# A change to a kernel

A Trainium2 kernel in raw Bass. Each change is traced through the code before it is run; then its result is given, and at the end why.

## The inputs

From the reference program:

~~~python
D_MODEL = 2048
BATCH = 1
SEQ = 512
DEPTH = 2
DEC_BATCH = 8
DEC_SEQ = 1
PAST_LEN = 4096
PAGE_SIZE = 128
HEAD_DIM = 128
H_HG = 4
H_ML = 6
H_RT = 6
W_HG = H_HG * HEAD_DIM
W_ML = H_ML * HEAD_DIM
W_RT = H_RT * HEAD_DIM
D_MIX = W_HG + W_ML + W_RT
CONV_W = 4
HG_CHUNK = 16
CHUNK = 64
ROPE_BASE = 10000.0
EPS = 1e-6
COL_SIZES = (W_HG, W_HG, W_HG,
             W_ML, W_ML, W_ML, H_ML, H_ML,
             W_RT, W_RT, W_RT,
             D_MIX)
N_IN = sum(COL_SIZES)
kernel_name = 'hymba_hgrn2_mlstm_retnet_step'
_drawn_inputs = setup_inputs
def setup_inputs(seed: int = 0) -> dict:
    key = jax.random.key(seed)
    ks = jax.random.split(key, 24)
    def nrm(k, shape, s):
        return s * jax.random.normal(k, shape, dtype=jnp.float32)
    return {
        'x_prompt': nrm(ks[0], (BATCH, SEQ, D_MODEL), 1.0),
        'x_sample': nrm(ks[1], (DEC_BATCH, DEC_SEQ, D_MODEL), 1.0),
        'state_hgrn': nrm(ks[2], (DEPTH, DEC_BATCH, H_HG, HEAD_DIM, HEAD_DIM), 0.5),
        'state_mlstm_C': nrm(ks[3], (DEPTH, DEC_BATCH, H_ML, HEAD_DIM, HEAD_DIM), 0.5),
        'state_mlstm_n': nrm(ks[4], (DEPTH, DEC_BATCH, H_ML, HEAD_DIM), 0.5),
        'state_mlstm_m': nrm(ks[5], (DEPTH, DEC_BATCH, H_ML), 1.0),
        'state_mlstm_conv': nrm(ks[6], (DEPTH, DEC_BATCH, CONV_W - 1, 2 * W_ML), 1.0),
        'state_ret': nrm(ks[7], (DEPTH, DEC_BATCH, H_RT, HEAD_DIM, HEAD_DIM), 0.5),
        'c_prompt': nrm(ks[8], (BATCH, D_MODEL), 1.0),
        'c_sample': nrm(ks[9], (DEC_BATCH, D_MODEL), 1.0),
        'g_norm': 1.0 + nrm(ks[10], (DEPTH, D_MODEL), 0.02),
        'w_ada': nrm(ks[11], (DEPTH, D_MODEL, 3 * D_MODEL), 0.5 * D_MODEL ** -0.5),
        'b_ada': nrm(ks[12], (DEPTH, 3 * D_MODEL), 0.02),
        'w_in': nrm(ks[13], (DEPTH, D_MODEL, N_IN), D_MODEL ** -0.5),
        'hgrn_lb': nrm(ks[14], (DEPTH, W_HG), 1.0),
        'mlstm_conv_w': nrm(ks[15], (DEPTH, CONV_W, 2 * W_ML), CONV_W ** -0.5),
        'mlstm_conv_b': nrm(ks[16], (DEPTH, 2 * W_ML), 0.02),
        'mlstm_b_i': nrm(ks[17], (DEPTH, H_ML), 0.1),
        'mlstm_b_f': jnp.linspace(3.0, 6.0, H_ML, dtype=jnp.float32)[None, :] + nrm(ks[18], (DEPTH, H_ML), 0.1),
        'mlstm_skip': 1.0 + nrm(ks[19], (DEPTH, W_ML), 0.02),
        'w_gn': 1.0 + nrm(ks[20], (DEPTH, D_MIX), 0.02),
        'w_out': nrm(ks[21], (DEPTH, D_MIX, D_MODEL), D_MIX ** -0.5),
        'g_final': 1.0 + nrm(ks[22], (D_MODEL,), 0.02),
    }
def setup_inputs(seed=0):
    import zlib
    import numpy as np
    out = dict(_drawn_inputs(seed))
    spreads = {}
    factors = {'mlstm_skip': 8.0, 'w_gn': 8.0, 'g_final': 2.826}
    for name, (base, spread) in spreads.items():
        noise = np.random.default_rng([zlib.crc32(name.encode()), seed]).standard_normal(out[name].shape)
        drawn = base * np.exp(spread * noise) if base else spread * noise
        out[name] = __import__('jax').numpy.asarray(drawn.astype(out[name].dtype))
    for name, factor in factors.items():
        out[name] = (out[name] * factor).astype(out[name].dtype)
    return out
~~~

## The kernel

This version passes the check below. Parts that the changes do not touch are left out, as marked.

~~~python
from contextlib import ExitStack
import numpy as np
import concourse.bass as bass
from concourse import mybir
F32 = mybir.dt.float32
F32R = mybir.dt.float32r
U8 = mybir.dt.uint8
ALU = mybir.AluOpType
ACT = mybir.ActivationFunctionType
P = 128
DEPTH, D, T, NS, HD = 2, 2048, 512, 8, 128
KB = D // P
TOK = T + NS
HALF = TOK // 2
QUART = TOK // 4
CH = 128
NC = T // CH
H_HG, H_ML, H_RT = 4, 6, 6
NH = H_HG + H_ML + H_RT
# ... lines 20 to 25 left out
CONV_W = 4
PAD = CONV_W - 1
# ... lines 28 to 30 left out
LEVELS = 7
ADA_N = 512
# ... lines 33 to 39 left out
FIRST_BLOCKS = ((0, 8), (8, 4), (12, 4))
# ... lines 41 to 53 left out
C_ID, C_NEG = 0, 128
C_SUM = 256
C_ONE = C_SUM + 9
C_PAIR = C_ONE + 128
N_CST = C_PAIR + 2
HC_D, HC_IN, HC_ST, HC_CD, HC_G = 0, 128, 640, 641, 645
N_HC = 653
GR = 98
KINDS = ["rt"] + ["hg"] * H_HG + ["ml"] * H_ML + ["rt"] * (H_RT - 1)
FIRST_ML = KINDS.index("ml")
# ... lines 64 to 104 left out
def program(nc, x_prompt, x_sample, st_hg, st_c, st_n, st_m, st_conv, st_rt, c_prompt, c_sample, g_norm,
# ... lines 106 to 108 left out
    with ExitStack() as ctx:
        def sb(name, *shape, dt=F32):
            return ctx.enter_context(nc.sbuf_tensor(name, list(shape), dt))
        def sem(name):
            return ctx.enter_context(nc.semaphore(name))
        pj = ctx.enter_context(nc.psum_tensor("pj", [P, 4, 512], F32))
        mx = ctx.enter_context(nc.psum_tensor("mx", [P, 4, 512], F32))
        cst = sb("cst", P, N_CST)
        lmask = sb("lmask", P, LEVELS * 128, dt=U8)
        with nc.sbuf_tensor("rows", [P, 2 * KB * TOK], F32) as rows_t:
# ... lines 119 to 125 left out
        xv = sb("xv", P, 2 * (PAD + TOK) + 3 * TOK)
        x0, x1 = xv[:, 0:PAD + TOK], xv[:, PAD + TOK:2 * (PAD + TOK)]
# ... lines 128 to 142 left out
        ss2 = sb("ss", P, 2, NS, HD)
        apart = sb("apart", P, 3, 4 * 32)
        ct = sb("ct", P, HD)
        big = lev[:, 4:6, :].rearrange("p a b -> p (a b)")
        r6, iw6 = (o[0:H_ML, n, 0:T] for n in (4, 5))
        levf = lev[:].rearrange("p a b -> p (a b)")
        q_pairs = levf[:, 0:2 * HD]
# ... lines 150 to 154 left out
        cvr = sb("cvr", NS * PAD, 2, HD)
        cvc = sb("cvc", P, 2, NS * PAD)
        cvo = sb("cvo", PAD + NS, 2, HD)
        sr = sb("sr", P, 3, HD)
        sw = sb("sw", P, HD)
        nr2 = sb("nr", P, 2, HD)
        sm = sb("sm", P, 64)
# ... lines 162 to 177 left out
        g_i, g_f, g_log, g_b, g_m, g_u, g_src, g_floor, g_diag = (o[0:H_ML, n, :] for n in (15, 14, 13, 12, 11, 9, 8, 7, 6))
        g_both = o[0:2 * H_ML, 15, :]
# ... lines 180 to 192 stand in the diff
        ones = cst[:, C_ONE:C_ONE + 128]
        pair = cst[0:GR, C_PAIR:C_PAIR + 2]
        ssum = cst[:, C_SUM:C_SUM + 9]
        spare = sem("spare")
        lm_taken, const_in, x_in, prm_in, gates_in = sem("lm_taken"), sem("const_in"), sem("x_in"), sem("prm_in"), sem("gates_in")
        c_in, lm_in = sem("c_in"), sem("lm_in")
        piece_in = [sem(f"piece_in{j}") for j in range(10)]
# ... lines 200 to 205 stand in the diff
        adb_in = [sem(f"adb_in{j}") for j in range(ADA_SLOTS)]
        raw_in = [sem(f"raw_in{j}") for j in range(2)]
# ... lines 208 to 222 left out
        sq_acc, sq_sum = sem("sq_acc"), sem("sq_sum")
        h_hi, hn_ready, h_ready, hs_ready = sem("h_hi"), sem("hn_ready"), sem("h_ready"), sem("hs_ready")
# ... lines 225 to 231 stand in the diff
        as_ = {n: sem("a_" + n) for n in ("vt", "kt", "sr", "apart", "l1", "kk", "cvc",
                                          "cvo", "dt", "lg", "silu", "lgz", "z", "ct", "rs")}
        gsem = {n: sem("g_" + n) for n in ("proj", "both", "rows", "a1", "v1", "a2", "tr", "col", "v2")}
        stored, hist_in, rope_in = sem("stored"), sem("hist_in"), sem("rope_in")
# ... lines 236 to 260 left out
        def scorec(l, h, x):
            per = [LEVELS + 1 if k == "hg" else 1 for k in KINDS]
            return l * sum(per) + sum(per[:h]) + x
# ... lines 264 to 271 left out
        def ada_slot(piece):
            s = piece % ADA_SLOTS
            first = 2 * ADA_N * s if s < 3 else (2 * (PAD + TOK) if s == 3 else 0)
            at = (levf if s < 3 else xv)[:, first:first + 2 * ADA_N]
# ... lines 276 to 283 left out
        def column_block(u):
            first, count = FIRST_BLOCKS[u // 2]
# ... lines 286 to 296 left out
        def session_of(h, x):
            return 3 * (h - FIRST_ML) + x
        def head_of(l, h):
# ... lines 300 to 305 stand in the diff
        def o_ready(e, l, kb):
            if kb < LOW_FIRST:
# ... lines 308 to 312 left out
        def ht(g, j):
            return g * 4 + j + 3
        block = ctx.enter_context(nc.Block())
        @block.sync
        def _(e):
# ... lines 318 to 340 left out
            def first_piece(p):
                at = piece_at[piece_slot[p]]
# ... lines 343 to 350 left out
                first, count = FIRST_BLOCKS[block]
                c0 = which * D + first * P
                src = w_ada[0].rearrange("(k p) n -> p k n", p=P)[:, ks * i:ks * (i + 1), c0:c0 + count * P]
                e.dma_start(at.rearrange("p (k n) -> p k n", k=ks), src).then_inc(piece_in[piece_slot[p]], 16)
            e.dma_start(cst[:], cst_d).then_inc(const_in, 16)
# ... lines 356 to 361 left out
            for p in range(FIRST_PIECES):
                first_piece(p)
                if p == 11:
                    e.dma_start(levf[:, 0:LEVELS * 128], lm_d).then_inc(lm_in, 16)
                if p == 15:
                    load(2, 0, w_in[0].rearrange("(k p) n -> p k n", p=P)[:, :, COLS[KINDS[0]][2]:COLS[KINDS[0]][2] + HD])
            for l in range(DEPTH):
# ... lines 369 to 376 left out
                e.dma_start(conv_s[l, :, 0:PAD - 1, :], st_conv[l, :, 1:PAD, :]).then_inc(stored, 16)
                state = {"hg": (st_hg, hg_s), "ml": (st_c, c_s), "rt": (st_rt, rt_s)}
                def fetch(h):
# ... lines 380 to 383 left out
                    if kind == "ml":
                        if n:
                            e.wait_ge(as_["cvc"], n)
                        for j in range(2):
                            cs = slice(i * HD + j * W_ML, (i + 1) * HD + j * W_ML)
                            e.dma_start(cvr[:, j, :], st_conv[l, :, :, cs].rearrange("b r d -> (b r) d")).then_inc(hist_in, 16)
                        for s in range(2):
                            e.dma_start(nr2[s:GR:32, g % 2, :], st_n[l, s::2, i, :]).then_inc(nrow_in[g % 2], 16)
                    if kind == "rt" and g:
                        e.dma_start(hc2[:, g % 2, :], hc_d[i]).then_inc(hc_in[g % 2], 16)
                def store(h):
# ... lines 395 to 400 left out
                    if kind == "ml":
                        e.wait_ge(as_["cvo"], n + 1)
                        for j in range(2):
                            cs = slice(i * HD + j * W_ML, (i + 1) * HD + j * W_ML)
                            e.dma_start(conv_p[l, 0, :, cs], cvo[0:PAD, j, :]).then_inc(stored, 16)
                            e.dma_start(conv_s[l, :, PAD - 1, cs], cvo[PAD:PAD + NS, j, :]).then_inc(stored, 16)
                    e.wait_ge(vs["ss"], g + 1)
                    e.dma_start(state[kind][1][l, :, i].rearrange("b k v -> k b v"), ss2[:, g % 2]).then_inc(stored, 16)
                    if kind == "ml":
                        e.wait_ge(vs["nrow"], n + 1)
                        for s in range(2):
                            e.dma_start(n_s[l, s::2, i, :], nr2[s:GR:32, g % 2, :]).then_inc(stored, 16)
                        e.dma_start(n_p[l, 0, i:i + 1].rearrange("h d -> d h"), st[:, NC - 1, HD:HD + 1],
                                    allow_slow_non_contiguous=True).then_inc(stored, 16)
                        e.wait_ge(as_["ct"], n + 1)
                        e.dma_start(c_p[l, 0, i], ct[:]).then_inc(stored, 16)
                    else:
                        e.wait_ge(vs["chain"], g + 1)
# ... lines 419 to 426 left out
                for h in range(NH):
# ... lines 428 to 431 left out
                    if kind == "ml":
# ... lines 433 to 438 left out
                        e.dma_start(dt[:], rows_kept[l, i, :].partition_broadcast(P)).then_inc(rows_in, 16)
                        e.dma_start(iw, rows_kept[l, H_ML + i, :].partition_broadcast(P)).then_inc(rows_in, 16)
# ... lines 441 to 452 left out
                    def gate_load(x):
# ... lines 454 to 456 left out
                        if session == 0:
                            e.wait_ge(prm_taken, 2 * (l + 1))
                            e.wait_ge(head_done, l * NH + FIRST_ML + 1)
# ... lines 460 to 473 left out
                    for j in range(2):
                        if (l, h, j) == (0, 0, 0):
                            continue
                        if h + 1 < NH:
                            nk, ni = KINDS[h + 1], KINDS[:h + 1].count(KINDS[h + 1])
                            c0 = COLS[nk][j] + ni * HD
                            load(t + 4 + j, j, wi[:, :, c0:c0 + HD])
                        else:
# ... lines 482 to 487 stand in the diff
                    if n < 2:
                        e.wait_ge(vs["qk"], (l + 1) * NH)
# ... lines 490 to 558 left out
            e.wait_ge(stored, 16 * (stores_before(DEPTH * NH) - 1))
# ... lines 560 to 587 left out
        def _(e):
# ... lines 589 to 598 left out
            def tr(out, src, n):
                return e.transpose(out, src, cst[0:n, C_ID:C_ID + n])
# ... lines 601 to 628 left out
            for l in range(DEPTH):
# ... lines 630 to 827 left out
                def forget_rows():
                    e.wait_ge(gsem["both"], l + 1)
# ... lines 830 to 832 left out
                    last.then_inc(gsem["rows"], 1)
                def gate_columns():
                    e.wait_ge(gsem["v2"], l + 1)
                    e.wait_ge(head_done, l * NH + FIRST_ML)
                    for what, rows in enumerate((g_u, g_src, g_floor)):
                        for c in range(NC):
                            tr(mx[:, 1, (what * NC + c) * 8:(what * NC + c) * 8 + H_ML], rows[:, c * CH:(c + 1) * CH], H_ML)
                    for what in range(3):
# ... lines 841 to 857 stand in the diff
                                tr(mx[:, 1, c * HD:(c + 1) * HD], v[:, c * CH:(c + 1) * CH], P)
# ... lines 859 to 865 stand in the diff
                                e.wait_ge(vs["a"], g + 1)
                            else:
# ... lines 868 to 876 stand in the diff
                                    last = tr(mx[:, 3, 384 + 24 * j:384 + 24 * j + 24], cvr[:, j, :], NS * PAD)
                            last.then_inc(ps["tr"], 1)
                        def scores():
                            e.wait_ge(vs["qk"], g + 1)
                            if h == 0:
                                e.wait_ge(taken, ht(g, 2))
                            if kind == "ml":
                                e.wait_ge(as_["cvo"], n + 1)
                                e.wait_ge(as_["dt"], n + 1)
# ... lines 886 to 889 left out
                            last.then_inc(ps["score"], 1)
                        def level_scores(vs_range):
                            def run():
                                for lv in vs_range:
                                    if lv < 0:
                                        e.wait_ge(as_["kk"], n + 1)
                                        e.wait_ge(taken, ht(g, 1))
                                    else:
                                        e.wait_ge(vs["lev"], n * LEVELS + (lv + 1))
                                    if lv >= 3:
                                        e.wait_ge(vs["pred"], n * (LEVELS + 1) + (lv - 2))
                                    bank = (lv + 1) % 4
                                    for c in range(NC):
                                        for b in range(1 if lv + 1 == LEVELS else 2):
                                            s0 = c * CH + 64 * b
                                            t0_ = s0 + 64 if lv + 1 == LEVELS else s0
                                            key = k if lv < 0 else kdec(lv)
                                            query = x1[:, PAD + t0_:PAD + t0_ + 64] if lv < 0 else qd[:, t0_:t0_ + 64]
                                            last = e.matmul(mx[64 * b:64 * b + 64, bank, 64 * c:64 * c + 64],
                                                            key[:, s0:s0 + 64], query, start=True, stop=True)
                                    last.then_inc(ps["score"], 1)
# ... lines 911 to 930 stand in the diff
                                last = e.matmul(out, a[:, c, :], vt[:, c, 0:w], start=True, stop=(c == 0))
                                if c:
                                    last = e.matmul(out, qd[:, c * CH:(c + 1) * CH], st[:, c - 1, 0:w], start=False, stop=True)
                            if kind == "ml":
                                for j in range(4):
# ... lines 936 to 941 stand in the diff
                                                    ss[:, 2 * j:2 * j + 2, :].rearrange("p s v -> p (s v)"),
                                                    start=True, stop=True)
                            last.then_inc(ps["o"], 1)
                        def ml_os():
# ... lines 946 to 948 left out
                            last.then_inc(ps["ostr"], 1)
                            tr(mx[:, 3, 128:256], st[:, NC - 1, 0:HD], P).then_inc(ps["cback"], 1)
                        def back():
                            if kind == "ml":
                                e.wait_ge(as_["ct"], n + 1)
# ... lines 954 to 956 left out
                            tr(mx[:, 3, 0:GR], hos[0:GR, :], GR).then_inc(ps["back"], 1)
                        def ml_conv():
                            e.wait_ge(taken, ht(g, 1))
                            for j, src in enumerate((x0, x1)):
                                last = tr(mx[0:PAD + NS, 2, j * HD:(j + 1) * HD], src[:, T:T + PAD + NS], P)
                            last.then_inc(ps["conv"], 1)
# ... lines 963 to 977 stand in the diff
                    if h == 1:
                        own[0][4 if g == 1 else 1] = (gate_rows_project,)
# ... lines 980 to 998 left out
                def out_part(n, part):
                    if part == 0:
# ... lines 1001 to 1003 left out
                        else:
                            e.wait_ge(taken, (l + 1) * NH * 4 + n + 1)
# ... lines 1006 to 1051 left out
            def turned(i):
# ... lines 1053 to 1057 left out
                elif fin_place(i) > 4:
                    e.wait_ge(out_added, DEPTH * KB)
# ... lines 1060 to 1095 left out
        def _(e):
            def act(out, in_, func, **kw):
                return e.activation(out, in_, func, **kw)
# ... lines 1099 to 1130 left out
            def params(bank):
                act(prm[:], mx[:, bank, 0:N_PRM], ACT.Copy).then_inc(prm_taken, 1)
                act(bia[:], mx[:, bank, 128:128 + N_BIAS], ACT.Copy).then_inc(prm_taken, 1)
            def block_take(u):
# ... lines 1135 to 1138 left out
                act((qd, dt)[u % 2][:, 0:n], mx[:, 2 + u % 2, 0:n], ACT.Copy).then_inc(block_taken, 1)
            def ada_take(n, at, banks, before):
# ... lines 1141 to 1143 left out
                act(at[n % 2][:, 0:512], banks[:, n % 2, :], ACT.Copy).then_inc(ada_taken, 1)
            for l in range(DEPTH):
# ... lines 1146 to 1177 left out
                def gate_logs():
# ... lines 1179 to 1183 left out
                    last.then_inc(gsem["both"], 1)
                    e.wait_ge(gsem["rows"], l + 1)
# ... lines 1186 to 1192 left out
                def gate_exps():
# ... lines 1194 to 1199 left out
                    act(g8[:, 2, :], g8[:, 3, :], ACT.Exp, scale=-1.0).then_inc(gsem["a2"], 1)
                def head(h):
                        kind, i, n, g, t0 = head_of(l, h)
                        hc = hc2[:, g % 2]
                        def take(j, dst, off, scale=1.0, swapped=None):
# ... lines 1205 to 1207 left out
                            for b in range(2):
# ... lines 1209 to 1211 left out
                                if swapped is not None:
                                    act(swapped[0:64, cs], src[b][64:128, 0:HALF], ACT.Copy, scale=scale)
                                    last = act(swapped[64:128, cs], src[b][0:64, 0:HALF], ACT.Copy, scale=scale)
                            last.then_inc(taken, 1)
                            if h or j > 1:
                                high(t + 2, (t + 2) // 2 + 1, j % 2)
                            elif j == (0 if l else 1):
                                high(t0 + 3, (t0 + 3) // 2 + 1, 1)
# ... lines 1220 to 1238 stand in the diff
                            if scaled == "ml":
                                for c in range(NC):
                                    last = act(kt[:, c, :], mx[:, 2, c * HD:(c + 1) * HD], ACT.Copy, scale=gcol[:, i, 1, c:c + 1])
                            else:
                                last = act(kt, mx[:, 2, :].rearrange("p (c d) -> p c d", c=NC), ACT.Copy,
                                           scale=hc[:, HC_ST:HC_ST + 1] if scaled == "rt" else 1.0)
                            last.then_inc(as_["kt"], 1)
# ... lines 1246 to 1251 left out
                        def silu(dst, src, name, count):
                            e.wait_ge(vs[name], n + 1)
                            log1p_exp(dst, src).then_inc(as_["lg"], 1)
                            e.wait_ge(vs["ls"], count)
                            act(dst, dst, ACT.Exp).then_inc(as_["silu"], 1)
# ... lines 1257 to 1265 left out
                        elif kind == "ml":
                            take(0, x0, PAD)
                            e.wait_ge(vs["r"], n + 1)
                            act(dt[:], dt[:], ACT.Exp).then_inc(as_["dt"], 1)
                            silu(t3[:], t1[:], "conv_q", 2 * n + 1)
                            take(1, x1, PAD)
                            e.wait_ge(ps["conv"], n + 1)
                            e.wait_ge(stored, 16 * stores_before(g))
                            act(cvo[:], mx[0:PAD + NS, 2, 0:2 * HD].rearrange("p (j d) -> p j d", j=2), ACT.Copy).then_inc(as_["cvo"], 1)
# ... lines 1275 to 1277 left out
                        else:
# ... lines 1279 to 1281 left out
                            log1p_exp(t1[:], f).then_inc(as_["l1"], 1)
                            e.wait_ge(vs["d1"], n + 1)
                            act(t3[:], t2[:], ACT.Exp)
                            if g:
                                e.wait_ge(ps["back"], g)
                            act(k[:], t4[:], ACT.Exp, bias=lbc[:, 1, i:i + 1]).then_inc(as_["kk"], 1)
# ... lines 1288 to 1301 left out
                        log1p_exp(zw[:], z[:]).then_inc(as_["lgz"], 1)
# ... lines 1303 to 1305 left out
                        if kind == "ml":
                            e.wait_ge(ps["cback"], n + 1)
                            e.wait_ge(stored, 16 * stores_before(g))
                            act(ct[:], mx[:, 3, 128:256], ACT.Copy).then_inc(as_["ct"], 1)
# ... lines 1310 to 1312 left out
                        act(rstd[:], rstd[:], ACT.Exp, scale=-0.5).then_inc(as_["rs"], 1)
                        e.wait_ge(vs["lsz"], g + 1)
                        act(zw[:], zw[:], ACT.Exp).then_inc(as_["z"], 1)
# ... lines 1316 to 1344 left out
        def _(e):
            def tt(out, a_, b_, op):
                return e.tensor_tensor(out, a_, b_, op)
            def ts(out, a_, s1, s2, op0, op1=None):
                return e.tensor_scalar(out, a_, s1, s2, op0, op1) if op1 is not None else e.tensor_scalar(out, a_, s1, None, op0)
            def stt(out, a_, s, b_, op0, op1):
                return e.scalar_tensor_tensor(out=out, in0=a_, scalar=s, in1=b_, op0=op0, op1=op1)
            def bc(ap, axis, n):
                return ap.unsqueeze(axis).broadcast_to([*ap.shape[:axis], n, *ap.shape[axis:]])
# ... lines 1354 to 1389 left out
            for l in range(DEPTH):
                bias2 = bc(bia[:, 0:3 * KB], 2, 9)
                prm2 = bc(prm[:, R_NORM:R_NORM + KB], 2, 9)
                def add_block(u):
                    first, count, n, _pieces = column_block(u)
# ... lines 1395 to 1420 left out
                for part, (first, count) in enumerate(FIRST_BLOCKS if l == 0 else ((0, 8), (8, 8))):
# ... lines 1422 to 1440 left out
                    stt(t1[:, 0:T], o[:, first, 0:T], ag[:, first, 0:1], t3[:, 0:T], M, M).then_inc(hn_ready, 1)
# ... lines 1442 to 1488 left out
                def gate_logarithms():
# ... lines 1490 to 1501 left out
                    tt(g_src[:, 0:T].rearrange("p (c t) -> p c t", c=NC), g_u[:, 0:T].rearrange("p (c t) -> p c t", c=NC),
                       bc(g4[:, 1, :], 2, CH), A_)
                    e.tensor_copy(g_floor[:, 0:T], g_m[:, 0:T])
                    e.drain().then_inc(gsem["v1"], 1)
                def gate_diagonals():
                    G = slice(0, H_ML)
# ... lines 1508 to 1515 stand in the diff
                    e.tensor_copy(gcol[:, :, 0:3, :].rearrange("p h w c -> p w c h"),
                                  mx[:, 1, 0:96].rearrange("p (w c x) -> p w c x", w=3, x=8)[:, :, :, 0:H_ML])
                    e.tensor_copy(gcol[:, :, 3, :], mx[:, 3, 0:H_ML * NC].rearrange("p (h c) -> p h c", c=NC))
                    for j in range(4):
# ... lines 1520 to 1526 stand in the diff
                        e.wait_ge(gate_used, l * SESSIONS[0] + min(session_of(h, 3), SESSIONS[l]))
                    for x in range(3 if h >= FIRST_ML else 0):
# ... lines 1529 to 1536 left out
                for h in range(NH):
# ... lines 1538 to 1542 left out
                        ss, hc, nr = ss2[:, g % 2], hc2[:, g % 2], nr2[:, g % 2]
# ... lines 1544 to 1547 left out
                        def blocks(src, dst):
                            tt(dst.rearrange("p (s d) -> p s d", s=2), bc(src, 1, 2), bc(pair, 2, HD), M)
                        def rope(j, dst, nth):
                            e.wait_ge(taken, ht(g, nth))
# ... lines 1552 to 1570 left out
                        if kind == "rt":
                            chunk_decay, token_decay = hc[:, HC_CD:HC_CD + NC], hc[:, HC_G:HC_G + NS]
# ... lines 1573 to 1580 left out
                            e.drain().then_inc(vs["qk"], 1)
                            gate_sums(h)
                            e.wait_ge(ps["score"], scorec(l, h, 1))
                            tt(a, mx[:, 0, :].rearrange("p (c t) -> p c t", c=NC), bc(hc[:, HC_D:HC_D + CH], 1, NC),
# ... lines 1585 to 1591 stand in the diff
                            e.drain()
                            tt(dt[:].rearrange("p (c t) -> p c t", c=NC), dt[:].rearrange("p (c t) -> p c t", c=NC),
                               bc(cst[:, C_NEG:C_NEG + 128], 1, NC), A_)
                            e.drain().then_inc(vs["r"], 1)
                            e.wait_ge(taken, ht(g, 0))
                            e.wait_ge(as_["cvc"], n + 1)
                            conv(0, t1, "conv_q")
                            e.wait_ge(as_["lg"], 2 * n + 1)
                            log_sigmoid(t3[:], t1[:], "ls")
                            e.wait_ge(as_["silu"], 2 * n + 1)
                            tt(q[:], t1[:], t3[:], M)
                            e.wait_ge(taken, ht(g, 1))
# ... lines 1604 to 1606 left out
                            e.wait_ge(as_["lg"], 2 * n + 2)
                            log_sigmoid(t4[:], t2[:], "ls")
                            e.wait_ge(as_["silu"], 2 * n + 2)
                            stt(k[:], t2[:], SCALE, t4[:], M, M)
                            e.drain().then_inc(vs["qk"], 1)
                            gate_sums(h)
                            e.wait_ge(ps["score"], scorec(l, h, 1))
                            tt(t1[:, 0:T], mx[:, 0, :], dt[:], M)
                            e.drain().then_inc(vs["a"], 1)
                        else:
                            chunk_decay, token_decay = sm[:, 16:16 + NC], t3[:, T:TOK]
# ... lines 1618 to 1628 left out
                            e.wait_ge(as_["l1"], n + 1)
# ... lines 1630 to 1634 left out
                            e.wait_ge(as_["kk"], n + 1)
# ... lines 1636 to 1645 left out
                            e.wait_ge(taken, ht(g, 1))
                            tt(qd[:], x1[:, PAD:PAD + T], t3[:, 0:T], M)
                            e.drain().then_inc(vs["lev"], 1)
                            e.sem_inc(vs["qk"], 1)
                            for lv in range(LEVELS):
                                e.wait_ge(ps["score"], scorec(l, h, lv + 2))
                                q_step(lv + 1)
                                e.drain().then_inc(vs["lev"] if lv + 1 < LEVELS else vs["kw"], 1)
                                for x in (-1, 0) if lv == 0 else (lv,):
# ... lines 1655 to 1664 left out
                                    e.drain().then_inc(vs["pred"], 1)
                                if 1 <= lv <= 3:
                                    k_step(lv + 4)
                                    e.drain()
                            e.sem_inc(vs["a"], 1)
                        if h == 3:
# ... lines 1671 to 1678 stand in the diff
                            stt(nr[0:GR], nr[0:GR], gs[0:GR, i, 0:1], sw[0:GR], M, A_)
# ... lines 1680 to 1692 stand in the diff
                                tt(hl[:, kb, :], o[:, kb, :], hh[:, kb, :].bitcast(F32), S_).then_inc(o_lo_first, 1)
                        e.wait_ge(ps["u"], g + 1)
                        e.wait_ge(stored, 16 * stores_before(g))
                        w = HD + 1 if kind == "ml" else HD
                        for c in range(NC):
# ... lines 1698 to 1700 left out
                            else:
                                stt(st[:, c, 0:w], st[:, c - 1, 0:w], chunk_decay[:, c:c + 1], uc, M, A_)
# ... lines 1703 to 1709 stand in the diff
                            den, den2 = sm[:, 34:38], sm[:, 20:24]
                            tt(big.rearrange("p (j n) -> p j n", j=4), ss4, mx[:, 0:4, 256:512], M)
# ... lines 1712 to 1726 left out
                            e.wait_ge(ps["ostr"], n + 1)
# ... lines 1728 to 1755 left out
                        e.wait_ge(as_["lgz"], g + 1)
                        log_sigmoid(zw[:], z[:], "lsz")
                        e.wait_ge(as_["rs"], g + 1)
# ... lines 1759 to 1769 left out
                        e.wait_ge(as_["z"], g + 1)
                        tt(z[:], z[:], zw[:], M)
                        e.drain()
                        e.wait_ge(ps["back"], g + 1)
# ... lines 1774 to 1779 left out
                        if kind == "ml":
                            e.wait_ge(as_["ct"], n + 1)
# ... lines 1782 to 1873 left out
~~~

## The check

Each version is built for the chip and then run in the instruction-level simulator with its race detector on. The run must end, and the outputs must be finite and agree with the reference within bounds. A version can fail by a data race, a semaphore race, a deadlock, NaN or inf, wrong values, a read of memory that it has not written, or a refusal by the build. The simulator fills memory that was never written with NaN and refuses most reads of bytes that still belong to an earlier tile. The race detector takes semaphore waits and drains, with what follows from them, as order. Queue order serves between TensorE's matmuls and transposes, except in the row-tile case below; on another engine it does not order a compute instruction's write after an earlier compute instruction's read, whatever the distance. It also counts as data races, when nothing orders them, two engines on one PSUM bank and 32-partition quadrant, reads included; two matmuls from different row tiles of one tiling mode into one bank and quadrant; and two Pool instructions in which different Q7 cores both read or both write the same 16 partitions, the cores being counted from each operand's start partition. A wait on an engine's compute instruction covers its earlier compute instructions. Most reads of SBUF or PSUM bytes last written under another tensor's name are refused, padding included.

## Change 1, to the kernel above

~~~diff
--- before.py
+++ after.py
@@ -180,13 +180,14 @@
         eps = gb[:, 1:2]
         gcol = sb("gcol", P, H_ML, 4, NC)
         gs = sb("gs", P, H_ML, 3)
-        gsb = sb("gsb", P, H_ML, NS)
+        gsb = sb("gsb", P, 2, H_ML, NS)
         g8 = sb("g8", H_ML, 12, NS)
         g4 = sb("g4", H_ML, 4, NC)
         m6 = sb("m6", H_ML, NS)
         hos = sw
         y_kept = nc.dram_tensor("y_kept", [DEPTH, P, KB * TOK], F32, kind="Internal").ap()
         rows_kept = nc.dram_tensor("rows_kept", [DEPTH, 2 * H_ML, T], F32, kind="Internal").ap()
+        outer_kept = nc.dram_tensor("outer_kept", [DEPTH * NH, NS, HD], F32, kind="Internal").ap()
         def y_tile(n):
             return (x0, x1)[n][:, 0:TOK] if n < 2 else (t1, t2, t3, t4)[n % 4][:]
         ident = cst[:, C_ID:C_ID + 128]
@@ -200,6 +201,7 @@
         piece_used, block_taken, block_tr, mod_made = sem("piece_used"), sem("block_taken"), sem("block_tr"), sem("mod_made")
         gate_in = [sem(f"gate_in{j}") for j in range(SESSION_K)]
         rows_saved, rows_in = sem("rows_saved"), sem("rows_in")
+        outer_saved, outer_in = sem("outer_saved"), sem("outer_in")
         gate_used, gate_added, gate_tr, gate_ready = sem("gate_used"), sem("gate_added"), sem("gate_tr"), sem("gate_ready")
         ada_used = sem("ada_used")
         norm_taken = sem("norm_taken")
@@ -225,7 +227,7 @@
         taken = sem("taken")
         out_added = sem("out_added")
         head_done = sem("head_done")
-        ps = {n: sem("p_" + n) for n in ("score", "tr", "u", "o", "back", "cback",
+        ps = {n: sem("p_" + n) for n in ("score", "str", "tr", "u", "o", "back", "cback",
                                          "conv", "ostr")}
         vs = {n: sem("v_" + n) for n in ("qk", "a", "chain", "ss", "ho", "blk", "lev", "pred",
                                          "conv_q", "conv_k", "ls", "lsz", "r", "qd", "osc", "nrow", "kw", "d1", "var")}
@@ -300,6 +302,9 @@
             kind = KINDS[h]
             i = KINDS[:h].count(kind)
             return kind, i, i + l * COUNT[kind], l * NH + h, l * TILES + 4 * h
+        def outer_writes(g):
+            l, h = divmod(g, NH)
+            return l * (NH + H_ML) + sum(2 if k == "ml" else 1 for k in KINDS[:h])
         def same_parity(g):
             l, h = divmod(g, NH)
             return sum(KINDS[x % NH] == KINDS[h] and x % 2 == g % 2 for x in range(g + 1))
@@ -482,6 +487,17 @@
                             load(t + 4 + j, j, wo[:, :, j * P:(j + 1) * P])
                         if j == 0:
                             gate_load(2)
+                    e.wait_ge(as_["sr"], g + 1)
+                    if kind == "ml":
+                        for s in range(2):
+                            e.dma_start(outer_kept[g, s::2, :], sr[s:GR:32, 1, :]).then_inc(outer_saved, 16)
+                    else:
+                        e.dma_start(outer_kept[g], sr[0:NS, 2, :]).then_inc(outer_saved, 16)
+                    e.wait_ge(vs["qk"], g + 1)
+                    if kind == "hg":
+                        e.wait_ge(ps["score"], scorec(l, h, LEVELS + 1))
+                    e.wait_ge(outer_saved, 16 * outer_writes(g + 1))
+                    e.dma_start(big.rearrange("p (s d) -> p s d", s=NS), outer_kept[g].partition_broadcast(P)).then_inc(outer_in, 16)
                 t = l * TILES + 4 * NH
                 e.wait_ge(y_saved, (l + 1) * 16)
                 def y_load(n):
@@ -841,17 +857,21 @@
                         for j in range(4):
                             turn(mx[32 * j:32 * j + 2, 2, what * 8:what * 8 + H_ML], g8[:, what, 2 * j:2 * j + 2], H_ML)
                     e.matmul(mx[:, 3, 0:H_ML * NC], cst[0:H_ML, C_ONE:C_ONE + 128], g_diag[:, 0:H_ML * NC], start=True, stop=True)
-                    e.matmul(mx[:, 3, 64:64 + H_ML * NS], cst[0:H_ML, C_ONE:C_ONE + 128], g_diag[:, 64:64 + H_ML * NS],
+                    e.matmul(mx[:, 3, 64:64 + 2 * H_ML * NS], cst[0:H_ML, C_ONE:C_ONE + 128], g_diag[:, 64:64 + 2 * H_ML * NS],
                              start=True, stop=True).then_inc(gsem["tr"], 1)
                 def hooks_of(h):
                         kind, i, n, g, t = head_of(l, h)
                         ss, hc = ss2[:, g % 2], hc2[:, g % 2]
                         def sample_rows():
                             e.wait_ge(vs["qk"], g + 1)
-                            e.wait_ge(as_["apart"], g + 1)
-                            for j, at in enumerate((1, 2, 0)):
-                                last = tr(mx[0:GR, 3, j * HD:(j + 1) * HD], apart[:, at, 0:GR], P)
-                            return last
+                            if kind == "ml":
+                                e.wait_ge(as_["apart"], n + 1)
+                                for j, at in enumerate((1, 2)):
+                                    last = tr(mx[0:GR, 3, j * HD:(j + 1) * HD], apart[:, at, 0:GR], P)
+                            else:
+                                e.wait_ge(taken, ht(g, 2))
+                                last = tr(mx[0:NS, 3, 256:256 + HD], v[:, T:TOK], P)
+                            last.then_inc(ps["str"], 1)
                         def v_rows():
                             e.wait_ge(taken, ht(g, 2))
                             for c in range(NC):
@@ -859,7 +879,8 @@
                         def k_rows():
                             kw = kdec(LEVELS) if kind == "hg" else k
                             for c in range(NC):
-                                tr(mx[:, 2, c * HD:(c + 1) * HD], kw[:, c * CH:(c + 1) * CH], P)
+                                last = tr(mx[:, 2, c * HD:(c + 1) * HD], kw[:, c * CH:(c + 1) * CH], P)
+                            return last
                         def rows():
                             if kind == "hg":
                                 e.wait_ge(vs["kw"], n + 1)
@@ -868,9 +889,10 @@
                                 e.wait_ge(vs["qk"], g + 1)
                                 if h >= FIRST_ML:
                                     e.wait_ge(gate_added, l * SESSIONS[0] + min(session_of(h, 3), SESSIONS[l]))
+                            if kind == "ml":
+                                sample_rows()
                             v_rows()
-                            k_rows()
-                            last = sample_rows()
+                            last = k_rows()
                             if h + 1 < NH and KINDS[h + 1] == "ml":
                                 e.wait_ge(hist_in, 32 * (l * H_ML + h + 2 - FIRST_ML))
                                 for j in range(2):
@@ -911,20 +933,17 @@
                             return run
                         def states_u():
                             e.wait_ge(vs["a"], g + 1)
-                            e.wait_ge(vs["blk"], g + 1)
+                            if kind == "ml":
+                                e.wait_ge(vs["blk"], n + 1)
                             e.wait_ge(as_["vt"], g + 1)
                             e.wait_ge(as_["kt"], g + 1)
                             e.wait_ge(as_["sr"], g + 1)
                             w = HD + 1 if kind == "ml" else HD
                             for c in range(NC):
                                 last = e.matmul(mx[:, c, 0:w], kt[:, c, :], vt[:, c, 0:w], start=True, stop=True)
-                            lhs = sw if kind == "ml" else sr[:, 1, :]
-                            for j in range(4):
-                                r = slice(32 * j, 32 * j + 2)
-                                last = e.matmul(mx[:, j, 256:512], lhs[r, :], big[r, 0:256], start=True, stop=True)
                             last.then_inc(ps["u"], 1)
                         def outputs():
-                            e.wait_ge(vs["ss"], g + 1)
+                            e.wait_ge(vs["chain"], g + 1)
                             w = HD + 1 if kind == "ml" else HD
                             for c in range(NC):
                                 out = mx[:, c, 0:w]
@@ -936,6 +955,7 @@
                                     r = slice(32 * j, 32 * j + 2)
                                     last = e.matmul(mx[:, j, 256:512], ones[r, :], q_pairs[r, :], start=True, stop=True)
                             else:
+                                e.wait_ge(vs["ss"], g + 1)
                                 qs = x1[:, PAD + T:PAD + TOK] if kind == "hg" else q[:, T:TOK]
                                 for j in range(4):
                                     last = e.matmul(mx[32 * j:32 * j + 2, 3, 256:512], qs[:, 2 * j:2 * j + 2],
@@ -963,15 +983,15 @@
                         if kind == "hg":
                             own = ({}, {2: (level_scores((-1, 0)),),
                                         **{lv + 2: (level_scores((lv,)),) for lv in range(1, 6)}},
-                                   {0: (level_scores((6,)),), 2: (rows,), 5: (states_u,), 7: (outputs,)})
+                                   {0: (level_scores((6,)), sample_rows), 2: (rows,), 5: (states_u,), 7: (outputs,)})
                             return own, {5: (back,)}
                         if kind == "ml" and session_of(h, 0) >= SESSIONS[l]:
                             return ({}, {2: (ml_conv,)}, {2: (scores, rows), 6: (states_u,)}), {0: (outputs,), 4: (ml_os,), 7: (back,)}
                         if kind == "ml":
                             return ({}, {1: (ml_conv,)}, {1: (scores, rows), 5: (states_u,), 7: (outputs,)}), {3: (ml_os,), 7: (back,)}
                         if g == 0:
-                            return ({}, {}, {(2, 1): (scores, rows)}), {2: (states_u,), 4: (outputs,), 8: (back,)}
-                        return ({}, {}, {1: (scores, rows), 5: (states_u,), 7: (outputs,)}), {5: (back,)}
+                            return ({}, {}, {(2, 1): (sample_rows, scores, rows)}), {2: (states_u,), 4: (outputs,), 8: (back,)}
+                        return ({}, {}, {0: (sample_rows,), 1: (scores, rows), 5: (states_u,), 7: (outputs,)}), {5: (back,)}
                 for h in range(NH):
                     kind, i, n, g, t = head_of(l, h)
                     own, late = hooks_of(h)
@@ -1220,19 +1240,19 @@
                         def by_four(ap):
                             return ap.rearrange("p m (j x) -> p m j x", x=ap.shape[2] // 4)[:, :, :, 0:2]
                         def rows(scaled):
+                            if scaled == "ml":
+                                e.wait_ge(taken, ht(g, 2))
+                                e.wait_ge(vs["qk"], g + 1)
+                                vqk = xv[:, 2 * (PAD + TOK):2 * (PAD + TOK) + 3 * TOK].rearrange("p (m t) -> p m t", m=3)[:, :, T:TOK]
+                                act(by_four(apart[:]), by_four(vqk), ACT.Copy).then_inc(as_["apart"], 1)
+                            e.wait_ge(ps["str"], g + 1)
                             if g:
-                                e.wait_ge(ps["tr"], g)
-                            e.wait_ge(taken, ht(g, 2))
-                            vqk = xv[:, 2 * (PAD + TOK):2 * (PAD + TOK) + 3 * TOK].rearrange("p (m t) -> p m t", m=3)[:, :, T:TOK]
-                            if scaled == "hg":
-                                act(by_four(apart[:, 1:2, :]), by_four(x1[:, PAD + T:PAD + TOK].unsqueeze(1)), ACT.Copy)
-                                last = act(by_four(apart[:, 0:3:2, :]), by_four(vqk[:, 0:3:2, :]), ACT.Copy)
+                                e.wait_ge(outer_saved, 16 * outer_writes(g))
+                            if scaled == "ml":
+                                act(sr[0:GR, 0:2, :], mx[0:GR, 3, 0:2 * HD].rearrange("p (j d) -> p j d", j=2), ACT.Copy).then_inc(as_["sr"], 1)
                             else:
-                                e.wait_ge(vs["qk"], g + 1)
-                                last = act(by_four(apart[:]), by_four(vqk), ACT.Copy)
-                            last.then_inc(as_["apart"], 1)
+                                act(sr[0:NS, 2, :], mx[0:NS, 3, 256:256 + HD], ACT.Copy).then_inc(as_["sr"], 1)
                             e.wait_ge(ps["tr"], g + 1)
-                            act(sr[0:GR], mx[0:GR, 3, 0:3 * HD].rearrange("p (j d) -> p j d", j=3), ACT.Copy).then_inc(as_["sr"], 1)
                             if h + 1 < NH and KINDS[h + 1] == "ml":
                                 act(cvc[:], mx[:, 3, 384:432].rearrange("p (j r) -> p j r", j=2), ACT.Copy).then_inc(as_["cvc"], 1)
                             act(vt[:, :, 0:HD], mx[:, 1, :].rearrange("p (c d) -> p c d", c=NC), ACT.Copy).then_inc(as_["vt"], 1)
@@ -1508,8 +1528,10 @@
                     e.wait_ge(gsem["a2"], l + 1)
                     tt(g_diag[:, 0:H_ML * NC].rearrange("p (h c) -> p h c", c=NC), bc(g4[:, 2, :], 1, H_ML),
                        bc(cst[G, C_ID:C_ID + H_ML], 2, NC), M)
-                    tt(g_diag[:, 64:64 + H_ML * NS].rearrange("p (h c) -> p h c", c=NS), bc(g8[:, 0, :], 1, H_ML),
-                       bc(cst[G, C_ID:C_ID + H_ML], 2, NS), M)
+                    for w in range(2):
+                        first = 64 + w * H_ML * NS
+                        tt(g_diag[:, first:first + H_ML * NS].rearrange("p (h c) -> p h c", c=NS), bc(g8[:, w, :], 1, H_ML),
+                           bc(cst[G, C_ID:C_ID + H_ML], 2, NS), M)
                     e.drain().then_inc(gsem["v2"], 1)
                 def gate_copies():
                     e.wait_ge(gsem["tr"], l + 1)
@@ -1520,7 +1542,7 @@
                         rs = slice(32 * j, 32 * j + 2)
                         e.tensor_copy(gs[rs].rearrange("p h w -> p w h"),
                                       mx[rs, 2, 0:24].rearrange("p (w x) -> p w x", x=8)[:, :, 0:H_ML])
-                    e.tensor_copy(gsb[:], mx[:, 3, 64:64 + H_ML * NS].rearrange("p (h s) -> p h s", s=NS))
+                    e.tensor_copy(gsb[:], mx[:, 3, 64:64 + 2 * H_ML * NS].rearrange("p (w h s) -> p w h s", w=2, s=NS))
                     e.drain().then_inc(gsem["col"], 1)
                 def gate_sums(h):
                     if h >= FIRST_ML:
@@ -1585,7 +1607,7 @@
                                M)
                             e.drain().then_inc(vs["a"], 1)
                         elif kind == "ml":
-                            chunk_decay, token_decay = gcol[:, i, 3, :], gsb[:, i, :]
+                            chunk_decay, token_decay = gcol[:, i, 3, :], gsb[:, 0, i, :]
                             e.wait_ge(rows_in, 32 * (n + 1))
                             tt(dt[:].rearrange("p (c t) -> p c t", c=NC), dt[:].rearrange("p (c t) -> p c t", c=NC),
                                bc(gcol[:, i, 0, :], 2, CH), A_)
@@ -1671,8 +1693,14 @@
                             gate_diagonals()
                         e.wait_ge(state_in[g % 2], (g // 2 + 1) * 16)
                         tt(ss, ss, bc(token_decay, 2, HD), M)
-                        e.wait_ge(as_["sr"], g + 1)
+                        big_s = big.rearrange("p (s d) -> p s d", s=NS)
+                        outer = k[:, T:TOK]
                         if kind == "ml":
+                            outer = sm[:, 48:48 + NS]
+                            e.wait_ge(as_["apart"], n + 1)
+                            tt(outer.rearrange("p (j s) -> p j s", s=2), apart[:, 0, :].rearrange("p (j x) -> p j x", x=32)[:, :, 0:2],
+                               gsb[:, 1, i, :].rearrange("p (j s) -> p j s", s=2), M)
+                            e.wait_ge(as_["sr"], g + 1)
                             ts(sw[0:GR], sr[0:GR, 1, :], gs[0:GR, i, 1:2], None, M)
                             e.drain()
                             e.wait_ge(nrow_in[g % 2], 32 * same_parity(g))
@@ -1680,13 +1708,9 @@
                             e.drain().then_inc(vs["nrow"], 1)
                             e.tensor_tensor_reduce(out=t3[0:GR, 0:HD], in0=nr[0:GR], in1=sr[0:GR, 0, :], scale=1.0, scalar=0.0,
                                                    op0=M, op1=A_, accum_out=sm[0:GR, 63:64])
-                            ts(sw[0:GR], sr[0:GR, 2, :], gs[0:GR, i, 1:2], None, M)
                             e.memset(vt[:, :, HD:HD + 1], 1.0)
-                            blocks(sr[0:GR, 1, :], big[0:GR, 0:256])
                             blocks(sr[0:GR, 0, :], q_pairs[0:GR, :])
-                        else:
-                            blocks(sr[0:GR, 2, :], big[0:GR, 0:256])
-                        e.drain().then_inc(vs["blk"], 1)
+                            e.drain().then_inc(vs["blk"], 1)
                         if h + 1 == NH:
                             for kb in range(LOW_FIRST):
                                 e.wait_ge(o_hi, l * KB + kb + 1)
@@ -1703,7 +1727,10 @@
                             e.drain()
                         e.drain().then_inc(vs["chain"], 1)
                         ss4 = ss.rearrange("p (j s) v -> p j (s v)", s=2)
-                        tt(ss4, ss4, mx[:, 0:4, 256:512], A_)
+                        e.wait_ge(outer_in, 16 * (g + 1))
+                        tt(big_s, big_s, bc(outer, 2, HD), M)
+                        e.drain()
+                        tt(ss, ss, big_s, A_)
                         e.drain().then_inc(vs["ss"], 1)
                         e.wait_ge(ps["o"], g + 1)
                         if kind == "ml":
~~~

### Trace

**Step 1. The diff, hunk by hunk.**
- `gsb` becomes `[P, 2, H_ML, NS]`; `outer_kept` is a new DRAM tensor `[36, 8, 128]`.
- Semaphores `outer_saved`, `outer_in` and `ps["str"]` are added, with the counter `outer_writes(g)`.
- SP, at the end of each head: `sr` to `outer_kept[g]`, then a broadcast of it into `big` (`lev[:, 4:6]`).
- PE gates: the second ones-matmul widens to columns 64 to 160 of `mx` bank 3.
- PE `sample_rows`: ml transposes two planes of `apart` into bank 3 columns 0:256; other kinds transpose `v[:, T:TOK]` into `mx[0:NS, 3, 256:384]`. Both increment `ps["str"]`.
- PE `rows`: ml calls `sample_rows` first; `k_rows` returns its last transpose.
- PE `states_u` loses the outer-product matmuls and waits on `blk` only for ml; `outputs` waits on `chain`, and on `ss` for non-ml.
- Hooks: hg gets `(level_scores((6,)), sample_rows)`; rt gets `sample_rows` before `scores`.
- ACT `rows`: fills `apart` for ml only, waits on `str`, reads `sr` out of bank 3, and only then waits on `ps["tr"]`.
- DVE: `g_diag` and `gsb` gain a second plane; the state update becomes `big_s * outer` added to `ss`.

**Step 2. `outer_writes` and the new DRAM traffic.** A layer counts `NH + H_ML` = 22. Head 0 of layer 0 gives 0, head 5 gives 5, head 6 gives 7, and `outer_writes(36)` is 44. The ml stores move `sr[s:GR:32, 1, :]`, partitions 0, 32, 64, 96 for s=0 and 1, 33, 65, 97 for s=1: four rows into `outer_kept[g, s::2, :]`, also four. SP waits on `16 * outer_writes(g + 1)` before reading back, so the full count is in hand. ACT waits on `16 * outer_writes(g)` before rewriting `sr`, and the stores of g cannot begin before `as_["sr"]` g+1. Counts agree.

**Step 3. Are the new values the same product?** The planes are v, q, k. Old ml took `sw` = v times `gs[..., 1]` as the stationary operand and k as the moving one, so partitions carry v and columns k. New ml multiplies broadcast k rows by `apart[:, 0, :]` (v) times `gsb[:, 1, i, :]`. For rt and hg the partitions carry k and the columns v, matching `outer = k[:, T:TOK]` with broadcast v rows. The `gsb` copy reads 96 columns in w, h, s order, which is how `g_diag` is filled; 64+96 stays inside the 512-column bank. The arithmetic holds.

**Step 4. Does SP's wait on `as_["sr"]` hang?** In iteration h SP has issued the tile loads shown before it. ACT reaches `sr` after the v tile is taken and `ps["str"]` arrives. PE reaches `sample_rows` from `own[2]`, whose `scores` and `rows` needed the same `qk` and `taken` counts. No cycle appears in the printed lines.

**Step 5. Is `big` free when the DMA writes it?** SP waits on `vs["qk"]` g+1, which DVE signals after the previous head's work. For hg it adds `scorec(l, h, LEVELS + 1)`, the count after all eight level scores. `kdec(LEVELS)` is still read by `k_rows` later; whether it lies in `lev[:, 4:6]` is in omitted lines, so that stays open.

**Step 6. What else is in bank 3 when hg runs `sample_rows`?** Head h=1, g=1, n=0. `level_scores((6,))` computes `bank = (lv + 1) % 4` = 7 % 4 = 3. At lv+1 == LEVELS only b=0 is issued, so the scores fill `mx[0:64, 3, 0:256]` and `ps["score"]` is incremented. The next function in the same hook is `sample_rows`, which waits on `vs["qk"]` 2 and `taken`, then transposes into `mx[0:NS, 3, 256:384]`.

DVE at lv=6 does `e.wait_ge(ps["score"], scorec(l, h, lv + 2))`, runs `q_step(7)`, then the step for x=6 ending in `e.drain().then_inc(vs["pred"], 1)`. Its body is left out, but the guard `if lv >= 3: e.wait_ge(vs["pred"], ...)` before a bank is reused shows that `pred` marks a score bank as consumed. So the lv=6 scores are read from bank 3, partitions 0 to 63, after the score count.

Is `pred` for lv=6 awaited before the transpose? `vs["qk"]` for hg is incremented by `e.sem_inc(vs["qk"], 1)` before the lv loop, and `taken` comes from ACT's v tile. Neither follows the read. The columns are disjoint, but the Trainium skill's PSUM page states that collisions go by bank and 32-partition quadrant, not address. Both touch quadrant 0 of bank 3, and nothing orders them.

**Step 7. ACT against DVE in the same place.** After `ps["str"]` ACT reads `mx[0:NS, 3, 256:384]`. DVE's lv=6 read of bank 3 has no edge with it either. The skill counts a ScalarE read beside a VectorE read as a collision, so this is a second unordered pair.

**Step 8. ACT's `sr` read against the `cvr` transposes.** Before the change ACT read `sr` after `e.wait_ge(ps["tr"], g + 1)`, hence after every transpose of `rows`. Now it reads after `ps["str"]` alone. Head h=5 (ml): `sample_rows` increments `str`, then come `v_rows`, `k_rows`, `e.wait_ge(hist_in, ...)` and `tr(mx[:, 3, 384 + 24 * j: ...])`. ACT meanwhile reads `mx[0:GR, 3, 0:256]`. `hist_in` is raised by SP's fetch of the next head's history; SP's `as_["sr"]` wait stands at the end of the iteration, and where the fetch is called is not printed. PE has no wait on `as_["sr"]` until `states_u`. A third probable pair, for heads 4 to 9.

**Step 9. Remaining places.** `sr` plane 2 and planes 0:2 have separate writers and readers; an ml rewrite follows `vs["qk"]` of its own head. `apart` is rewritten after the same wait, which follows DVE's read and, through `as_["sr"]`, PE's. Dropping the `ss` wait for ml outputs is harmless, since DVE no longer reads the bank's columns 256:512 to form `ss`. The drain between `big_s` and the add into `ss` is present.

**Step 10. Weighing.** Values and counts hold up and no deadlock shows. The first fault to be met should be at head 1, the first hg head: PE's transpose into bank 3 beside DVE's read of the level-6 scores in the same bank and quadrant, with ACT's read as a further pair. The missing order exists on every schedule, so a race report is expected before any output is compared.

Verdict before the run: it fails with a data race (chance of passing: 5 in 100).

### Result

The version failed with a data race.

~~~text
PsumBankConflict: PSUM bank conflict (core 0): DVE READ(mx) and the earlier Activation READ(mx) both use PSUM bank 7, partitions 0-31, and nothing orders them: the earlier instruction is Activation instruction #103 and engine DVE is only synchronized with Activation instructions through #99.
Prior Instruction I-22563 : ACT Activation wait:S[outer_saved]>=16 out=[dt.float32@sr_set+256:[[384, 8], [1, 128]]] in=[dt.float32@mx_set+1792:[[2048, 8], [1, 128]], 0, 1, 0] func=ActivationFunctionType.Copy  update:S[a_sr]++1
Current Instruction I-25078 : DVE TensorCopy out=[dt.float32@t1_set+64:[[520, 64], [128, 4], [1, 64]]] in=[dt.float32@mx_set+1536:[[2048, 64], [1, 256]]] 
~~~

## Trying a fix

Step 7's pair: ACT #103 (`outer_saved` 16, so g=1) reads `mx` column 1792 while DVE's I-25078 reads level-6 scores from 1536. `sample_rows` must wait for `vs["a"]`. Step 8's slip needs `as_["sr"]` before the `cvr` transposes.

~~~diff
--- before.py
+++ after.py
@@ -871,4 +871,6 @@
                             else:
                                 e.wait_ge(taken, ht(g, 2))
+                                if kind == "hg":
+                                    e.wait_ge(vs["a"], g + 1)
                                 last = tr(mx[0:NS, 3, 256:256 + HD], v[:, T:TOK], P)
                             last.then_inc(ps["str"], 1)
@@ -896,4 +898,5 @@
                             if h + 1 < NH and KINDS[h + 1] == "ml":
                                 e.wait_ge(hist_in, 32 * (l * H_ML + h + 2 - FIRST_ML))
+                                e.wait_ge(as_["sr"], g + 1)
                                 for j in range(2):
                                     last = tr(mx[:, 3, 384 + 24 * j:384 + 24 * j + 24], cvr[:, j, :], NS * PAD)
~~~

`vs["a"]` follows the drained level-6 read, so PE's transpose and, through `ps["str"]`, ACT's read come after it. All eight score counts are already posted, so DVE can reach it. ACT fills `sr` before waiting on `ps["tr"]`, so the second wait should close no cycle. The remaining risk is the left-out layout of `lev`: SP may overwrite `kdec(LEVELS)` under `k_rows`, or `sm` columns may overlap. Chance of passing: 72 in 100.

The patched version failed with a data race.

~~~text
RaceCondition: Single-core race (core 0)
WRITE(xv) without proper synchronization with prior op READ(xv) which is PE instruction #3331, but this WRITE is only synchronized with PE instructions through #3329.
Prior Instruction I-6108 :  PE Matmult out=[dt.float32@mx_set+640:[[2048, 128], [1, 128]]] in=[dt.float32@cst_set:[[395, 128], [1, 128]], dt.float32@xv_set+1174:[[2606, 128], [1, 128]]] start_tensor_calc=True stop_tensor_calc=True is_transpose=True tile_size=(128, 128) tile_position=(0, 0) 
Current Instruction I-25730 : DVE Memset out=[dt.float32@xv_set+1174:[[2606, 128], [129, 4]]] mode=Const constant=1065353216 
~~~

### A second try, on top of the first

The run shows the first fault gone and another, hidden by it, in view; no fault is found with the first patch. The address 1174 is 2·523+128, and the step of 129 fits `vt[:, :, HD:HD + 1]`, so DVE's I-25730 is the ml `e.memset(vt[:, :, HD:HD + 1], 1.0)`, and `vt` likely lies over `v`. PE #3331 is the second transpose of `v_rows`, into `mx` bank 1 column 128. Before the change `as_["sr"]` followed `ps["tr"]`; the change raises it after `ps["str"]` alone, and `sample_rows` precedes `v_rows`. DVE is thus known only through #3329, the second `sample_rows` transpose. The memset needs the wait for `ps["tr"]` at g + 1. Placed there, it leaves ACT's early `sr` copy alone.

~~~diff
--- before.py
+++ after.py
@@ -1712,4 +1712,5 @@
                             e.tensor_tensor_reduce(out=t3[0:GR, 0:HD], in0=nr[0:GR], in1=sr[0:GR, 0, :], scale=1.0, scalar=0.0,
                                                    op0=M, op1=A_, accum_out=sm[0:GR, 63:64])
+                            e.wait_ge(ps["tr"], g + 1)
                             e.memset(vt[:, :, HD:HD + 1], 1.0)
                             blocks(sr[0:GR, 0, :], q_pairs[0:GR, :])
~~~

`ps["tr"]` is raised by the last transpose of `rows`, so the wait covers every read of `v` by `v_rows`. Before the change DVE reached this point only after the same count, so no new cycle should arise, and `states_u` waits for `blk` only after PE has passed `rows`. The other ml writes there touch `t3`, `sw` and `q_pairs`, none read by `rows`. What remains are later heads, the `sm` columns and unprinted aliases. Chance of passing: 80 in 100.

The patched version passed the check.

The pass confirms the waits on `vs["a"]` and `ps["tr"]`, each put in against a reported fault. No run tested the `as_["sr"]` wait alone. The patched version was not run on a chip. It cures both faults. It gives up overlap: hg's sample transpose waits for all level work, and the `cvr` transposes wait for ACT's copy. "The other ml writes there" leaves out `nr` and `sm`; `rows` reads neither in its printed lines. `vt` over `v` was a guess, borne out by the shared address.

## Why change 1 failed

The check counts a PSUM conflict by bank and 32-partition quadrant, reads and disjoint columns included. In the passing kernel the sample transposes ran inside `rows`, behind `e.wait_ge(vs["a"], g + 1)`, which follows every level read, and ACT read bank 3 only after `ps["tr"]`.

The second fault has its own rule: a wait on an engine's compute instruction covers its earlier compute instructions and none after it. Once `sr` was raised before `v_rows` had finished, `as_["sr"]` no longer protected bytes that `v_rows` still reads.

A chip is exposed too: the PSUM page measured overlapping ScalarE and VectorE reads of one bank and quadrant raising `PSUM_COLLISION` and mostly returning wrong data.

The trace in hindsight. Steps 6 and 7 decided it. Step 10 ranked "PE's transpose into bank 3 beside DVE's read" first; the message names ACT's read instead, and the PE pair, likely by the printed waits, is not named.

False, step 1: `outer_kept` "`[36, 8, 128]`"; DEPTH · NH = 2 · 16 = 32. False, step 2: "`outer_writes(36)` is 44"; 44 is `outer_writes(32)`, and 36 would give 48.

Step 6 inferred the level-6 read, whose lines are left out, from the printed `pred` guard; the message confirms it. Step 8's pair, resting partly on the unprinted fetch position, stays likely: no run reported it. Step 5's doubt about `kdec(LEVELS)` drew no report in the patched version. Step 8 saw that `as_["sr"]` had lost `ps["tr"]` behind it, but neither it nor step 9 followed that to DVE's memset of `vt`.

To carry over. When a PSUM write and its readout are moved ahead of the wait they used to stand behind, list every other engine that may still use that bank and 32-partition quadrant, reads and disjoint columns included. Find the order, by waits or drains and what follows from them, between each of those accesses and the moved ones. When a semaphore is raised earlier than before, recheck everything its waiters read or write, since they may have relied on what used to precede it.
